# A change to a kernel

A Trainium2 kernel in raw Bass. Each change is traced through the code before it is run; then its result is given, and at the end why.

## The inputs

From the reference program:

~~~python
D_MODEL = 1024
BATCH = 1
SEQ = 256
DEPTH = 2
DEC_BATCH = 1
DEC_SEQ = 1024
PAST_LEN = 256
GRID_W = 64
N_HEADS = 16
HEAD_DIM = D_MODEL // N_HEADS
WIN_H = 8
WIN_W = 16
Q_BW = WIN_W
KEY_BW = 2 * WIN_W
CTX_QBLOCK = 128
D_FF = ((8 * D_MODEL // 3 + 255) // 256) * 256
N_BANDS = 16
PE_DIM = 1 + 2 * N_BANDS
FILT_W = 64
MOD_SHIFT = 0.05
DECAY_MIN = math.log(1e2) / 1.5
DECAY_MAX = math.log(1e2) / 0.3
N_HY = (DEPTH + 1) // 2
N_NA = DEPTH // 2
ALPHA = (2 * DEPTH) ** 0.25
BETA = (8 * DEPTH) ** -0.25
LN_EPS = 1e-5
kernel_name = "hyena_natten_deepnorm_dit_step"
_drawn_inputs = setup_inputs
def setup_inputs(seed: int = 0) -> dict:
    key = jax.random.key(seed)
    ks = iter(jax.random.split(key, 40))
    f32 = jnp.float32
    def nrm(shape, scale):
        return jax.random.normal(next(ks), shape, f32) * scale
    D = D_MODEL
    return {
        "x_prompt": nrm((BATCH, SEQ, D), 1.0),
        "x_sample": nrm((DEC_BATCH, DEC_SEQ, D), 1.0),
        "cache_k": nrm((DEC_BATCH, N_NA, N_HEADS, PAST_LEN, HEAD_DIM), 1.0),
        "cache_v": nrm((DEC_BATCH, N_NA, N_HEADS, PAST_LEN, HEAD_DIM), 1.0),
        "c": nrm((DEC_BATCH, D), 1.0),
        "c_ctx": nrm((D,), 1.0),
        "ada_w": nrm((DEPTH, D, 6 * D), 0.5 * D ** -0.5),
        "ada_b": nrm((DEPTH, 6 * D), 0.02),
        "ln1_g": 1.0 + nrm((DEPTH, D), 0.02),
        "ln1_b": nrm((DEPTH, D), 0.02),
        "ln2_g": 1.0 + nrm((DEPTH, D), 0.02),
        "ln2_b": nrm((DEPTH, D), 0.02),
        "ffn_w_in": nrm((DEPTH, D, 2 * D_FF), D ** -0.5),
        "ffn_w_out": nrm((DEPTH, D_FF, D), BETA * D_FF ** -0.5),
        "hy_w_in": nrm((N_HY, D, 3 * D), D ** -0.5),
        "hy_sconv_w": nrm((N_HY, 3, 3 * D), 3 ** -0.5),
        "hy_sconv_b": nrm((N_HY, 3 * D), 0.02),
        "hy_pe_w1": nrm((N_HY, PE_DIM, FILT_W), PE_DIM ** -0.5),
        "hy_pe_b1": nrm((N_HY, FILT_W), 0.02),
        "hy_pe_w2": nrm((N_HY, FILT_W, FILT_W), FILT_W ** -0.5),
        "hy_pe_b2": nrm((N_HY, FILT_W), 0.02),
        "hy_pe_w3": nrm((N_HY, FILT_W, 2 * D), FILT_W ** -0.5),
        "hy_sin_freq": 1.0 + nrm((N_HY, 2, FILT_W), 0.1),
        "hy_decay": jax.random.uniform(next(ks), (N_HY, 2 * D), f32, DECAY_MIN, DECAY_MAX),
        "hy_bias": nrm((N_HY, D), 1.0),
        "hy_w_out": nrm((N_HY, D, D), BETA * D ** -0.5),
        "na_w_qkv": nrm((N_NA, D, 3 * D), D ** -0.5),
        "na_rpb": nrm((N_NA, N_HEADS, 2 * WIN_H - 1, 2 * WIN_W - 1), 0.1),
        "na_w_out": nrm((N_NA, D, D), BETA * D ** -0.5),
    }
def setup_inputs(seed=0):
    import zlib
    import numpy as np
    out = dict(_drawn_inputs(seed))
    spreads = {}
    factors = {'cache_k': 8.0, 'cache_v': 7.547, 'na_rpb': 64.0}
    for name, (base, spread) in spreads.items():
        noise = np.random.default_rng([zlib.crc32(name.encode()), seed]).standard_normal(out[name].shape)
        drawn = base * np.exp(spread * noise) if base else spread * noise
        out[name] = __import__('jax').numpy.asarray(drawn.astype(out[name].dtype))
    for name, factor in factors.items():
        out[name] = (out[name] * factor).astype(out[name].dtype)
    return out
~~~

## The kernel

This version passes the check below. Parts that the changes do not touch are left out, as marked.

~~~python
import concourse.bass as bass
from concourse import mybir
from collections import namedtuple
from contextlib import ExitStack
import math
import numpy as np
F32 = mybir.dt.float32
F32R = mybir.dt.float32r
BF16 = mybir.dt.bfloat16
ALU = mybir.AluOpType
ACT = mybir.ActivationFunctionType
AX = mybir.AxisListType
D = 1024
# ... lines 14 to 20 left out
NH, HD = 16, 64
# ... lines 22 to 35 left out
def hyena_natten_step(nc, t):
    ctx = ExitStack()
    with ctx:
# ... lines 39 to 65 left out
        conv_p = par[:, 0:96].rearrange("p (t n) -> p t n", n=4)
        ln_p = par[:, 96:160].rearrange("p (s k) -> p s k", k=8)
        hb_p = par[:, 160:168]
        adab = par[:, 168:268]
        mod = sb("mod", [128, 100, 2])
        silc = sb("silc", [128, 8, 2])
# ... lines 72 to 74 left out
        base_a = (nc.sbuf_base + 31) // 32 * 32
# ... lines 76 to 90 left out
        def at(c, i=None, n=0):
            return c if i is None or n == 0 else i * n + c
        def load_entry(sp, c, src, i=None, n=0, width=1024):
# ... lines 94 to 119 left out
        def modulation(dve, done, layer, sc, sh, ln):
            m0 = layer * 48
            scale, shift = mod[:, m0 + sc * 8:m0 + sc * 8 + 8, :], mod[:, m0 + sh * 8:m0 + sh * 8 + 8, :]
            dve.tensor_scalar(aff[:, 0, :, :], scale, 1.0, None, ALU.add).then_inc(done, 1)
# ... lines 124 to 126 left out
            else:
                g = ln_p[:, ln, :].unsqueeze(2).to_broadcast([128, 8, 2])
                b = ln_p[:, ln + 1, :].unsqueeze(2).to_broadcast([128, 8, 2])
                dve.tensor_tensor(aff[:, 1, :, :], aff[:, 0, :, :], b, ALU.mult).then_inc(done, 1)
                dve.wait_ge(done, 2)
                dve.tensor_tensor(aff[:, 1, :, :], aff[:, 1, :, :], shift, ALU.add).then_inc(done, 1)
                dve.tensor_tensor(aff[:, 0, :, :], aff[:, 0, :, :], g, ALU.mult).then_inc(done, 1)
                dve.tensor_scalar(axs[:, :, :], ln_p[:, ln:ln + 2, :], ALPHA, None, ALU.mult).then_inc(done, 1)
            dve.wait_ge(done, 5)
        e0 = 0
        t_h, t_l = [x[:, :, :].rearrange("p k t -> p (k t)").rearrange("p (n d) -> p n d", n=10) for x in (a_h, a_l)]
        with stage() as st:
# ... lines 139 to 141 left out
            def place(name, at_byte, shape, dt=F32):
                return nc.alloc_sbuf_tensor_at(f"{name}_f", shape, dt, offset=at_byte).ap()
            X0, X1, REST = base, base + 40960, base + 81920
            pq_h = [place(f"pq_hi{b}", (X0, base_a)[b], [128, 10, 2, 256], F32R) for b in range(2)]
            pq_l = [place(f"pq_lo{b}", (X0, base_a)[b] + 20480, [128, 10, 2, 256], F32R) for b in range(2)]
            bas = [place(f"basis{b}", (X1, base_a + 40960)[b], [128, 5, 2, 1024], F32R) for b in range(2)]
            xs = [place(f"x_split{b}", (X0, X1)[b], [128, 4, 2, TOK], F32R) for b in range(2)]
            xr = [place(f"x_raw{b}", (X0, X1)[b], [128, 4, 2, TOK]) for b in range(2)]
            adw = place("ada_early", base_a, [128, 8, 1024])
            feats, arg, cyc, hd = [place(n, base_a + 61440 + 5120 * b, [p, TOK])
                                   for b, (n, p) in enumerate((("feats", PE_DIM), ("arg", FILT), ("cyc", FILT), ("hd", FILT)))]
            win = place("win", base_w + 8192, [128, 2, 2, 256])
            pq = place("pq", base_w + 12288, [128, 2, 2, 256])
            w3 = place("pe_w3", base_w + 16384, [FILT, 2, 2, 256])
            dec = place("dec", base_w + 20480, [128, 2, 2, 256])
            hd2 = place("hd2", REST, [FILT, TOK])
            gout = place("gout", REST + 5120, [128, 4, 2, 256])
            odd = place("odd", REST + 13312, [128, 2, 256])
            hdb = place("hdb", REST + 15360, [FILT, 2, 128])
            negt = place("negt", REST + 16384, [128, 10])
            cvec = place("cvec", REST + 16448, [128, 8, 2])
            w1 = place("pe_w1", REST + 16512, [PE_DIM, FILT])
            w2 = place("pe_w2", REST + 16768, [FILT, FILT])
# ... lines 165 to 171 stand in the diff
            m_in, c_in, hdb_ok, mlp_mm, arg_ok, dve_s, hd_ok = [
                sem(n, st) for n in ("m_in", "c_in", "hdb_ok", "mlp_mm", "arg_ok", "dve_s", "hd_ok")]
            f_w = [sem(f"f_w{b}", st) for b in range(2)]
            g_out = [sem(f"g_out{b}", st) for b in range(4)]
            ag_in = [sem(f"ag_in{b}", st) for b in range(4)]
            ar_in = [sem(f"ar_in{b}", st) for b in range(2)]
            x_in = [sem(f"x_in{k}", st) for k in range(KT)]
            dec_ok, pe_k, win_ok, ker_ok, pq_ok, ph_ok, pl_ok, dft, odd_ok, spec_ev, pe_c, mod_ok = [
# ... lines 180 to 188 stand in the diff
            ps_mlp = pg[1]
            def bank(s):
                return pg[0][:, s % 3 * 512:s % 3 * 512 + 512]
# ... lines 192 to 203 left out
            def _(sp):
# ... lines 205 to 213 left out
                def load_early(b):
                    sp.dma_start(adw[:, 2 * b:2 * b + 2, :],
                                 t["ada"][2 * b:2 * b + 2, :, :].rearrange("a p k -> p a k")).then_inc(ag_in[b], 16)
# ... lines 217 to 228 left out
                for s in range(40):
# ... lines 230 to 234 left out
                    if s == 30:
                        sp.wait_ge(dft, 30)
                        for k in range(4):
                            load_x(k)
                    if 32 <= s <= 35:
                        sp.wait_ge(dft, s)
# ... lines 241 to 245 left out
                    if 8 <= s <= 15:
# ... lines 247 to 251 left out
                        sp.dma_start(raw[:, m % 2, :], t["ada"][8 + m, :, :]).then_inc(ar_in[m % 2], 16)
                    if s == 20:
                        sp.wait_ge(pe_c, 16)
                        load_entry(sp, ei, wsrc(ei))
                        load_entry(sp, ei + 1, wsrc(ei + 1))
# ... lines 257 to 280 stand in the diff
            def _(pool):
                pool.memset(meanw[:, :], 1.0 / D)
                pool.memset(eps[:, :], EPS)
# ... lines 284 to 306 left out
                    pool.tensor_tensor(xk(k, 1), xr[k // 4][:, k % 4, 1, :], xk(k, 0).bitcast(F32),
                                       ALU.subtract).then_inc(xl_p, 1)
                split_lo(pool, ei)
# ... lines 310 to 316 stand in the diff
            def _(act):
                def basis_hi(j):
                    w = basis_width(j)
# ... lines 320 to 325 left out
                def window(g):
                    if g >= 2:
                        act.wait_ge(pq_ok, g - 1)
                    act.activation(win[:, g % 2, :, :], dec[:, g // 10 % 2, :, :], ACT.Exp,
                                   scale=negt[:, g % 10:g % 10 + 1]).then_inc(win_ok, 1)
                def pq_high(g):
# ... lines 332 to 334 left out
                    if g >= 20 and g % 10 == 0:
                        act.wait_ge(dft, g - 10)
                    act.activation(pq_h[g // 10 % 2][:, g % 10, :, :], pq[:, g % 2, :, :], ACT.Copy).then_inc(ph_ok, 1)
                def odd_half(s):
                    act.wait_ge(dft, s + 1)
# ... lines 340 to 342 left out
                def x_high(k):
# ... lines 344 to 346 left out
                    if k >= 4:
                        act.wait_ge(dft, 28 + k)
                    for p, (p0, p1) in enumerate(PARTS):
                        ins = act.activation(xk(k, 0)[:, p0:p1], xr[k // 4][:, k % 4, 1, p0:p1], ACT.Identity,
                                             scale=aff[:, 0, k, p:p + 1], bias=aff[:, 1, k, p:p + 1])
                    ins.then_inc(xh_ok, 1)
                act.wait_ge(c_in, 64)
                act.activation(silc[:, :, :], cvec[:, :, :], ACT.Silu).then_inc(hd_ok, 1)
# ... lines 355 to 385 left out
                    if q == 3:
                        for k in X_AFTER.get(j, ()):
                            x_high(k)
# ... lines 389 to 398 stand in the diff
                            split_hi(act, ei + 2 + j, i, 6)
                            if role == 2:
                                high(i, cc, 0)
                            act.wait_ge(w_used, i * 6 + (ei + j + 1))
                            if role == 0:
                                act.wait_ge(tr, 1 + i * 6 + 3 * cc)
                                dst = za
                            elif role == 1:
                                act.wait_ge(x0_out, 1 + i * 32 + 16 * cc)
                                dst = zb
                            else:
# ... lines 410 to 416 stand in the diff
                        high(i, cc, 2)
            @block.vector
            def _(dve):
                dve.wait_ge(m_in, 64)
                for layer, (b, q) in enumerate(((0, 2), (1, 3))):
                    dve.wait_ge(mlp_mm, layer + 1)
                    dve.tensor_scalar(arg[:, :], ps_mlp[0:FILT, 0:TOK], fcol[:, b:b + 1],
                                      fcol[:, q:q + 1], ALU.add, ALU.mult).then_inc(dve_s, 1)
                    dve.wait_ge(dve_s, 5 * layer + 1)
                    dve.tensor_scalar(cyc[:, :], arg[:, :], 1.0 / (2 * math.pi), MAGIC, ALU.mult,
                                      ALU.add).then_inc(dve_s, 1)
# ... lines 428 to 430 left out
                    dve.scalar_tensor_tensor(arg[:, :], cyc[:, :], -TWO_PI_HI, arg[:, :], ALU.mult,
                                             ALU.add).then_inc(dve_s, 1)
                    dve.wait_ge(dve_s, 5 * layer + 4)
                    dve.scalar_tensor_tensor(arg[:, :], cyc[:, :], -TWO_PI_LO, arg[:, :], ALU.mult,
                                             ALU.add).then_inc(dve_s, 1)
# ... lines 436 to 440 left out
                dve.sem_inc(spec_ev, 1)
                def generate(g):
# ... lines 443 to 445 left out
                    dve.scalar_tensor_tensor(ker, ker, 0.05, gbank(g), ALU.add, ALU.mult).then_inc(ker_ok, 1)
# ... lines 447 to 464 left out
                def x_low(k):
                    dve.wait_ge(xh_ok, k + 1)
                    r = xr[k // 4][:, k % 4, 1, :]
                    for p, (p0, p1) in enumerate(PARTS):
                        ins = dve.tensor_scalar(r[:, p0:p1], r[:, p0:p1], aff[:, 0, k, p:p + 1], aff[:, 1, k, p:p + 1],
                                                ALU.mult, ALU.add)
# ... lines 471 to 476 left out
                for s in range(40):
# ... lines 478 to 480 left out
                    if s == 20:
                        dve.wait_ge(pe_c, 16)
                        dve.tensor_tensor(mod[:, 0:16, :], pa[:, 0:32].rearrange("p (a b) -> p a b", b=2),
                                          adab[:, 0:16].unsqueeze(2).to_broadcast([128, 16, 2]), ALU.add).then_inc(mod_ok, 1)
# ... lines 485 to 490 left out
                dve.sem_inc(conv, 1)
                dve.sem_inc(tl_ok, 1)
# ... lines 493 to 514 stand in the diff
                                                               z[:, p0 + 1:p1], ALU.mult, ALU.add)
                            ins.then_inc(cst, 1)
                            dve.wait_ge(cst, i * 6 + (j + 1))
                            for n, (p0, p1) in enumerate(PARTS):
                                ins = dve.scalar_tensor_tensor(z[:, p0:p1 - 1], src[:, p0 + 1:p1], w[:, 0, 2:3],
                                                               z[:, p0:p1 - 1], ALU.mult, ALU.add)
                            ins.then_inc(conv, 1)
                            if role == 1:
                                dve.wait_ge(conv, 1 + i * 6 + (j + 1))
                                dve.tensor_tensor(zb[:, :], zb[:, :], za[:, :], ALU.mult).then_inc(s_ok, 1)
                                dve.wait_ge(s_ok, i * 2 + (cc + 1))
                                for p0, p1 in PARTS:
                                    h = (p1 - p0) // 2
                                    back = zb[:, p1 - 1:p0 + h - 1:-1]
# ... lines 529 to 536 stand in the diff
                    if m == 0:
                        pe.wait_ge(hd_ok, 1)
                    if m < 8:
# ... lines 540 to 544 left out
                    for k in range(8):
                        last = pe.matmul(pa[:, 2 * m:2 * m + 2], w[:, k * 128:k * 128 + 128], silc[:, k, :],
# ... lines 547 to 558 left out
                def transform(s):
# ... lines 560 to 562 left out
                    if s == 30:
                        pe.sem_inc(w_used, 10)
# ... lines 565 to 578 left out
                    last.then_inc(dft, 1)
# ... lines 580 to 594 left out
                for s in range(40):
                    if s < 30:
                        taps(10 + s)
                    transform(s)
# ... lines 599 to 605 stand in the diff
                    b0, b1, dst = TR[r]
                    for b in range(b0, b1):
# ... lines 608 to 623 stand in the diff
                            pe.wait_ge(w_split, i * 6 + (ei + j + 1))
                            if j >= 2:
                                pe.wait_ge(conv, 1 + i * 6 + (j - 1))
                            elif role < 2:
                                pe.wait_ge(conv, 1 + i * 6)
                            for k in range(KT):
                                if j == 0:
                                    x_done(pe, k)
                                if role == 2 and k == 7:
                                    pe.wait_ge(fold, i * 2 + (cc + 1))
                                    pe.wait_ge(tl_ok, 1 + i * 6 + (3 * cc - 1))
                                    transposes(0)
                                last = products(pe, ei + j, [(k, xk(k, 0), xk(k, 1), pg[j % 2])], CHUNKS,
# ... lines 637 to 647 stand in the diff
            gsl = sb("g_spec", [128, 2, 2, 512], F32, st)
            yb = sb("y_spec", [128, 2, 2, 512], F32, st)
            pr = sb("y_prod", [128, 2, 512], F32, st)
# ... lines 651 to 654 left out
            def rounds(step, eng):
                with eng.Fori(0, 3) as i:
# ... lines 657 to 661 left out
            def _(sp):
                sp.sem_inc(y_out[0], 1)
                sp.sem_inc(y_out[1], 1)
# ... lines 665 to 690 left out
            def _(pool):
                pool.sem_inc(y_ok, 1)
# ... lines 693 to 702 left out
            def _(dve):
                dve.sem_inc(pr_ok, 3)
                def step(f, i):
                    dve.wait_ge(w_used, at(e0 + min(f, 8) + 1, i, 2))
                    for hf in range(2):
# ... lines 708 to 715 left out
                        dve.tensor_tensor(pr[:, 1, :], p, gsl[:, hf, 1, :], ALU.mult).then_inc(pr_ok, 1)
# ... lines 717 to 740 left out
        with stage() as st:
# ... lines 742 to 790 left out
            def _(act):
# ... lines 792 to 799 left out
                def step(c, i):
# ... lines 801 to 810 left out
                    act.activation(a_h[:, bass.ds(at(c, i, 2), 1), :], yt[:, :].unsqueeze(1), ACT.Copy).then_inc(ah_ok, 1)
                rounds(step, act)
            @block.vector
            def _(dve):
                dve.sem_inc(al_ok, 2)
# ... lines 816 to 821 left out
                def step(c, i):
# ... lines 823 to 829 left out
                    dve.scalar_tensor_tensor(yt[:, :], sx[:, c % 2, 0:TOK], hb_p[:, bass.ds(at(c, i, 2), 1)],
                                             yt[:, :], ALU.mult, ALU.add).then_inc(yb2, 1)
                    dve.wait_ge(yb2, at(c + 1, i, 2))
                    dve.tensor_tensor(yt[:, :], yt[:, :], sx[:, c % 2, TOK:2 * TOK], ALU.mult).then_inc(g_ok, 1)
                    dve.wait_ge(g_ok, at(c + 1, i, 2))
                    dve.wait_ge(ah_ok, at(c + 1, i, 2))
                    dve.tensor_tensor(a_l[:, bass.ds(at(c, i, 2), 1), :], yt[:, :].unsqueeze(1),
                                      a_h[:, bass.ds(at(c, i, 2), 1), :].bitcast(F32), ALU.subtract).then_inc(al_ok, 1)
# ... lines 838 to 863 left out
        def stage_rest(layer, e0):
# ... lines 865 to 867 left out
            with stage() as st:
                base = nc.sbuf_base
                sb("arena", [128, 25344], F32, st)
                def place(name, at_byte, shape, dt=F32):
                    return nc.alloc_sbuf_tensor_at(f"{name}_l{layer}", shape, dt, offset=base + at_byte).ap()
# ... lines 873 to 875 left out
                cb = place("silu_c", 40960, [128, 2, 1024])
                sg = place("hid", 51200, [128, TOK])
                aw = place("ada_w", 56320, [128, 1024])
                hh = place("hid_hi", 60416, [128, 2, 2, TOK], F32R)
                hl = place("hid_lo", 80896, [128, 2, 2, TOK], F32R)
                aw2 = place("ada_w2", 60416, [128, 1024])
# ... lines 882 to 888 left out
                acc_a = sb("ada_acc", [128, 10, 2], F32, st)
# ... lines 890 to 895 left out
                cb_in, cb_ok, aw_in, ad_ok, aw_in2, ad_ok2, md_ok, md_r = [
                    sem(n, st) for n in ("cb_in", "cb_ok", "aw_in", "ad_ok", "aw_in2", "ad_ok2", "md_ok", "md_r")]
                aw_in = [aw_in, sem("aw_in1", st)]
# ... lines 899 to 915 left out
                def rounds(step_in, step_out, eng):
                    step_in(0, ef, None)
                    with eng.Fori(0, 5) as r:
# ... lines 919 to 922 left out
                def _(sp):
                    src = t["x"] if layer == 0 else x_d
                    def load_x(k):
                        sp.dma_start(xt[:, k, :], src[k, :, :]).then_inc(x_in[k], 16)
# ... lines 927 to 933 stand in the diff
                    for k in range(4, KT):
                        load_x(k)
                    if layer == 0:
                        sp.dma_start(cb0[:, :, :], t["crow"]).then_inc(cb_in, 16)
                        load_ada(0)
                        load_ada(1)
                    for m in range(7):
                        load_entry(sp, e0 + 3 + m, wsrc(e0 + 3 + m - wsh))
                        if layer == 0 and 1 <= m <= 3:
                            load_ada(2 * m)
# ... lines 944 to 950 stand in the diff
                            if layer == 0 and r is None and j == 1:
# ... lines 952 to 958 stand in the diff
                                    load_row(5 * (i - 1) + 2, r)
                                elif j < 3:
                                    load_row(5 * (i - 1) + 2 + j, r)
# ... lines 962 to 967 left out
                    if not last_layer:
                        for j in range(2):
                            load_entry(sp, eq + j, wsrc(eq + j - wsh))
                        sp.wait_ge(aw_in2, 16 * 51)
# ... lines 972 to 982 left out
                def _(pe):
                    def stat(ln, ci):
                        c0, c1 = CHUNKS[ORDER[ci]]
                        tiles = width(ci) // 128
# ... lines 987 to 1090 left out
                def _(act):
# ... lines 1092 to 1100 left out
                    def root(ln, ci):
                        w = width(ci) // 64
                        act.wait_ge(ln.cst, 4 * ci + 4)
                        act.activation(cd[:, 0:w], cv[:, 0:w], ACT.Sqrt, bias=eps[:, :]).then_inc(ln.sd, 1)
                    def modulate(ln, ci, ks):
                        c0, c1 = CHUNKS[ORDER[ci]]
                        p = int(c0 >= LS)
                        for k in ks:
                            q = 8 * ci + k
                            act.wait_ge(ln.xn, q + 1)
                            act.activation(a_h[:, k, c0:c1], xt[:, k, c0:c1], ACT.Identity,
                                           scale=aff[:, 0, k, p:p + 1], bias=aff[:, 1, k, p:p + 1]).then_inc(ln.hi, 1)
                            if q >= 2:
                                act.wait_ge(ln.lo, q - 1)
                            act.activation(xm[:, q % 2, 0:c1 - c0], xt[:, k, c0:c1], ACT.Identity,
                                           scale=aff[:, 0, k, p:p + 1], bias=aff[:, 1, k, p:p + 1]).then_inc(ln.xm_ok, 1)
# ... lines 1117 to 1122 left out
                    for k in range(KT):
                        act.wait_ge(x_in[k], 16)
                        if layer == 0:
                            act.activation(xt[:, k, :], xt[:, k, :], ACT.Copy, scale=ALPHA).then_inc(xs_ok, 1)
# ... lines 1127 to 1131 left out
                    if layer == 0:
                        act.wait_ge(cb_in, 16)
                        act.activation(cb0[:, :, :], cb0[:, :, :], ACT.Silu).then_inc(cb_ok, 1)
# ... lines 1135 to 1156 left out
                    def step_in(i, e, r):
                        for k in range(2):
# ... lines 1159 to 1161 left out
                            act.activation(sg[:, :], pg[0][:, 0:TOK], ACT.Silu).then_inc(silu, 1)
# ... lines 1163 to 1166 left out
                            if r is None:
# ... lines 1168 to 1170 left out
                                if layer == 0 and k == 0:
                                    act.wait_ge(cb_in, 32)
                                    act.activation(cb[:, :, :], cb[:, :, :], ACT.Silu).then_inc(cb_ok, 1)
# ... lines 1174 to 1197 left out
                def _(pool):
                    def add_x(ln, m, ci):
# ... lines 1200 to 1202 left out
                        if m:
# ... lines 1204 to 1207 left out
                            pool.tensor_tensor(s1[:, c0:c1], prev, xt[:, m, c0:c1], ALU.add).then_inc(ln.s1_ok, 1)
# ... lines 1209 to 1256 left out
                def _(dve):
                    def accumulate(ln, m, ci):
# ... lines 1259 to 1266 left out
                        dve.scalar_tensor_tensor(xt[:, m, c0:c1], bank(n, c1 - c0), mod[:, tile, p:p + 1],
                                                 xt[:, m, c0:c1], ALU.mult, ALU.add).then_inc(ln.acc, 1)
                    def add_square(ln, m, ci):
# ... lines 1270 to 1272 left out
                        if m:
# ... lines 1274 to 1276 left out
                            dve.tensor_tensor(s2[:, c0:c1], s2[:, c0:c1], sq[:, a % 2, 0:c1 - c0],
                                              ALU.add).then_inc(ln.s2_ok, 1)
                    def variance(ln, ci):
                        w = width(ci) // 64
                        dve.wait_ge(ln.stat, ci + 1)
                        dve.tensor_copy(cm[:, 0:2 * w], px[:, 512:512 + 2 * w]).then_inc(ln.cst, 1)
                        dve.wait_ge(ln.cst, 4 * ci + 1)
                        dve.tensor_tensor(cv[:, 0:w], cm[:, 0:w], cm[:, 0:w], ALU.mult).then_inc(ln.cst, 1)
                        dve.wait_ge(ln.cst, 4 * ci + 2)
                        dve.tensor_tensor(cv[:, 0:w], cm[:, w:2 * w], cv[:, 0:w], ALU.subtract).then_inc(ln.cst, 1)
                        dve.wait_ge(ln.cst, 4 * ci + 3)
                        dve.tensor_scalar(cv[:, 0:w], cv[:, 0:w], 0.0, None, ALU.max).then_inc(ln.cst, 1)
                    def inverse(ln, ci):
                        w = width(ci) // 64
                        tiles = w // 2
# ... lines 1292 to 1296 left out
                        dve.scalar_tensor_tensor(diag[:, 0:tiles, :], ident[:, :].unsqueeze(1).to_broadcast([128, tiles, 128]),
                                                 float(D), cr[:, 0:w:2].unsqueeze(2).to_broadcast([128, tiles, 128]),
                                                 ALU.mult, ALU.mult).then_inc(ln.dg, 1)
                    def normalise(ln, ci, k0):
# ... lines 1301 to 1308 left out
                        for k in (k0, k0 + 1):
                            dve.wait_ge(ln.xc, 8 * ci + k + 1)
                            dve.tensor_tensor(xt[:, k, c0:c1], xt[:, k, c0:c1], px[:, 512:512 + c1 - c0],
                                              ALU.mult).then_inc(ln.xn, 1)
                    def ada_row(n, w, vec, done, r=None):
                        for q in range(2):
                            if n or q or r is not None:
                                dve.wait_ge(done, at(2 * n + q + (r is not None), r, 20))
                            dve.tensor_tensor_reduce(out=px[:, :], in0=w[:, :], in1=vec[:, q, :], scale=1.0, scalar=0.0,
                                                     op0=ALU.mult, op1=ALU.add,
                                                     accum_out=acc_a[:, n, q:q + 1]).then_inc(done, 1)
# ... lines 1320 to 1322 left out
                    for m in range(6):
# ... lines 1324 to 1328 left out
                        if layer == 0 and 1 <= m <= 4:
                            for n in (2 * m - 2, 2 * m - 1):
                                if n == 0:
                                    dve.wait_ge(cb_ok, 1)
# ... lines 1333 to 1359 left out
                    def step_in(i, e, r):
                        for k in range(2):
                            if layer == 0 and r is not None:
# ... lines 1363 to 1368 left out
                                if i == 2 and k == 1:
                                    dve.wait_ge(ad_ok2, at(21, r, 20))
                                    tiles = bass.ds(at(48, r, 10), 10)
# ... lines 1372 to 1414 left out
        def stage_qkv(e0):
            with stage() as st:
# ... lines 1417 to 1509 left out
                def _(act):
# ... lines 1511 to 1515 left out
                    def tile(i, j, kind):
# ... lines 1517 to 1523 left out
                        act.activation(zf[:, j, :], pg[j][:, 0:TOK], ACT.Copy,
                                       scale=1.0 if kind else -HD ** -0.5).then_inc(zf_ok, 1)
# ... lines 1526 to 1618 left out
        with stage() as st:
# ... lines 1620 to 1669 left out
            def views(a, i, g):
                hh, j, _ = unit(2 * g)
                rows = slice(64 * hh, 64 * hh + 64)
# ... lines 1673 to 1686 left out
            def _(sp):
                def load_qk(pair, hh):
                    rows = slice(64 * hh, 64 * hh + 64)
                    for hl in range(2):
                        for half in range(2):
                            sp.dma_start(qq[64 * half:64 * half + 64, hh, hl, :].bitcast(F32),
                                         q_d[hl, pair, rows, :]).then_inc(kq_in[hh], 16)
                    for hl in range(2):
                        sp.dma_start(kk[64 * hl:64 * hl + 64, hh, :].bitcast(F32),
                                     k_d[hl, pair, rows, :]).then_inc(kq_in[hh], 16)
# ... lines 1697 to 1744 left out
            def _(pe):
# ... lines 1746 to 1807 left out
                def prologue():
                    pe.sem_inc(pv_mm, PV0)
# ... lines 1810 to 1823 left out
            def _(act):
                def exps(i, u):
                    p, q = pb[:, u % U % 3, 0:width(u)], stat[:, u % 4, :]
                    act.wait_ge(sm_ok, unit_at(i, u + 1))
                    act.activation(p, p, ACT.Exp, scale=-1.0, bias=q[:, 0:1], accum_out=q[:, 1:2]).then_inc(p_exp, 1)
# ... lines 1829 to 1867 left out
            def _(pool):
# ... lines 1869 to 1881 left out
                def norm(i, u):
                    p = pb[:, u % U % 3, 0:width(u)]
                    pool.wait_ge(rr_ok, unit_at(i, u + 1))
                    pool.sem_inc(turn, 1)
                    pool.tensor_scalar(p, p, stat[:, u % 4, 2:3], 1.0, ALU.mult, ALU.mult).then_inc(pn_ok, 1)
# ... lines 1887 to 1902 left out
            def _(dve):
                def minima(i, u):
# ... lines 1905 to 1913 left out
                    dve.sem_inc(turn_v, 1)
                    dve.tensor_tensor_reduce(out=pb[:, u % U % 3, 0:w], in0=ps_s[u % 2][:, 0:w], in1=bm[:, u % 2, 0:w],
                                             scale=1.0, scalar=3.0e38, op0=ALU.add, op1=ALU.min,
                                             accum_out=stat[:, u % 4, 0:1]).then_inc(sm_ok, 1)
# ... lines 1918 to 1934 left out
                def prologue():
                    dve.sem_inc(ol_ok, OL0)
# ... lines 1937 to 1963 left out
def host_layout(inputs):
# ... lines 1965 to 1967 left out
    def cols(v):
        return v.reshape(-1, 128).T
    def entry(w):
        return w.reshape(-1, 128, 128).transpose(1, 0, 2).reshape(128, -1)
# ... lines 1972 to 1976 left out
    out["x"] = np.concatenate([g["x_sample"][0], g["x_prompt"][0]], 0).T.reshape(KT, 128, TOK)
    out["cvec"] = np.stack([g["c"][0], g["c_ctx"]], -1).reshape(8, 128, 2).transpose(1, 0, 2)
    conv = np.concatenate([g["hy_sconv_w"][0], g["hy_sconv_b"]], 0).reshape(4, 3, 8, 128)[:, [1, 2, 0]]
    conv = conv.transpose(3, 2, 1, 0).reshape(128, 96)
    ln = np.stack([g[n][l] for l in range(2) for n in ("ln1_g", "ln1_b", "ln2_g", "ln2_b")]).reshape(8, 8, 128)
# ... lines 1982 to 1989 stand in the diff
    out["fcol"] = np.stack([g["hy_pe_b1"][0], g["hy_pe_b2"][0], g["hy_sin_freq"][0, 0], g["hy_sin_freq"][0, 1]], 1)
    out["pe_w3"] = g["hy_pe_w3"][0].reshape(FILT, 2, 4, 256).transpose(2, 0, 1, 3)
    out["dec"] = np.broadcast_to(g["hy_decay"][0].reshape(2, 4, 256).transpose(1, 0, 2)[:, None], (4, 128, 2, 256))
    feats, negt = [], []
    for n in (LS, LP):
        order = np.concatenate([np.arange(0, n, 2), np.arange(1, n, 2)])
# ... lines 1996 to 1998 left out
        feats.append(np.concatenate([tt, np.cos(bands * w), np.sin(bands * w)], -1)[order].T)
        negt.append(cols(-tt[order, 0]))
    out["feats"], out["negt"] = np.concatenate(feats, 1), np.concatenate(negt, 1)
# ... lines 2002 to 2007 left out
    for a in range(4):
        for fn in (np.cos, np.sin):
            n = np.concatenate([np.arange(0, LS, 2), np.arange(1, LS, 2)])
# ... lines 2011 to 2034 left out
    def tiles(w):
# ... lines 2036 to 2082 left out
~~~

## The check

Each version is built for the chip and then run in the instruction-level simulator with its race detector on. The run must end, and the outputs must be finite and agree with the reference within bounds. A version can fail by a data race, a semaphore race, a deadlock, NaN or inf, wrong values, a read of memory that it has not written, or a refusal by the build. The simulator fills memory that was never written with NaN and refuses most reads of bytes that still belong to an earlier tile.

## Change 1, to the kernel above

~~~diff
--- before.py
+++ after.py
@@ -165,7 +165,11 @@
             fcol = place("fcol", REST + 17024, [FILT, 4])
             za = place("za", REST, [128, TOK])
             zb = place("zb", REST + 5120, [128, TOK])
-            awr = place("ada_raw", REST + 10240, [128, 2, 1024])
+            cb = place("silu_c", REST + 10240, [128, 2, 1024])
+            acc_a = place("ada_acc", REST + 18432, [128, 24, 2])
+            tail = [place(f"t_tail{b}", base_a + 40960 * b, [128, 10, D]) for b in range(2)]
+            awr = [tail[b][:, 0:8, 896:1024] for b in range(2)]
+            junk = tail[0][:, 0:8, 768:896]
             pg = [st.enter_context(nc.psum_tensor(f"ps_in{g}", [128, 1536], F32)) for g in range(2)]
             pt = st.enter_context(nc.psum_tensor("ps_tr", [128, 512], F32))
             pa = st.enter_context(nc.psum_tensor("ps_ad", [128, 512], F32))
@@ -180,9 +184,9 @@
                 sem(n, st) for n in ("dec_ok", "pe_k", "win_ok", "ker_ok", "pq_ok", "ph_ok", "pl_ok", "dft", "odd_ok", "spec_ev",
                                  "pe_c", "mod_ok")]
             coef, xh_ok, xm_ok, xl_p, xl_v = [sem(n, st) for n in ("coef", "xh_ok", "xm_ok", "xl_p", "xl_v")]
-            z_ok, conv, cst, s_ok, fold, tr, th_ok, tl_ok, s_out, x0_out, a_in, pe_a, ad_ok = [
+            z_ok, conv, cst, s_ok, fold, tr, th_ok, tl_ok, s_out, x0_out, a_in, cb_in, cb_ok, ad_ok = [
                 sem(n, st) for n in ("z_ok", "conv", "cst", "s_ok", "fold", "tr", "th_ok", "tl_ok", "s_out", "x0_out",
-                                 "a_in", "pe_a", "ad_ok")]
+                                 "a_in", "cb_in", "cb_ok", "ad_ok")]
             a_in = [a_in, sem("a_in1", st)]
             block = st.enter_context(nc.Block())
             TR = ((0, 4, pt), (4, 8, pt), (8, 10, pa))
@@ -257,24 +261,30 @@
                 for b in range(4):
                     sp.wait_ge(g_out[b], 320)
                 sp.sem_inc(x0_out, 1)
-                def load_ada(m, i=None):
-                    sp.dma_start(awr[:, m % 2, :], t["ada"][at(16 + m, i, 6), :, :]).then_inc(a_in[m % 2], 16)
+                def load_ada(n):
+                    if n >= 2:
+                        sp.wait_ge(ad_ok, 2 * n - 2)
+                    sp.dma_start(awr[n % 2], t["ada_t"][n, :, :].rearrange("p (a k) -> p a k", k=128)).then_inc(a_in[n % 2], 16)
+                sp.wait_ge(dft, 40)
+                sp.dma_start(cb[:, :, :], t["crow"]).then_inc(cb_in, 16)
                 load_ada(0)
                 load_ada(1)
-                with sp.Fori(0, 4) as i:
+                for i in range(4):
                     for cc in range(2):
                         for role in range(3):
                             j = 3 * cc + role
                             load_entry(sp, ei + 2 + j, wsrc(i * 6 + (ei + 2 + j)), i, 6)
-                            sp.wait_ge(pe_a, 1 + i * 6 + (j + 1))
-                            load_ada(j + 2, i)
+                            if i < 3:
+                                for n in ((2, 3), (4,), ())[role]:
+                                    if 8 * i + 4 * cc + n < 24:
+                                        load_ada(8 * i + 4 * cc + n)
                             if role == 2:
                                 sp.wait_ge(s_ok, i * 2 + (cc + 1))
                                 sp.dma_start(s_d[i * 2 + cc, :, :], zb[:, :]).then_inc(s_out, 16)
                         sp.wait_ge(conv, 1 + i * 6 + (3 * cc + 3))
                         sp.dma_start(x0_d[i * 2 + cc, :, :], zb[:, :]).then_inc(x0_out, 16)
-                for n in range(2):
-                    sp.wait_ge(a_in[n], 16 * 13)
+                        if 8 * i + 4 * cc + 5 < 24:
+                            load_ada(8 * i + 4 * cc + 5)
                 sp.wait_ge(s_out, 128)
                 sp.wait_ge(x0_out, 1 + 128)
             @block.gpsimd
@@ -310,7 +320,7 @@
                 split_lo(pool, ei + 1)
                 for k in range(0, KT, 2):
                     x_low(k)
-                with pool.Fori(0, 4) as i:
+                for i in range(4):
                     for j in range(6):
                         split_lo(pool, ei + 2 + j, i, 6)
             @block.scalar
@@ -389,10 +399,12 @@
                 def high(i, cc, r):
                     b0, b1, src = TR[r]
                     act.wait_ge(tr, 1 + i * 6 + (3 * cc + r + 1))
-                    act.activation(t_h[:, b0:b1, bass.ds(i * 256 + 128 * cc, 128)],
+                    act.activation(t_h[:, b0:b1, slice(i * 256 + 128 * cc, i * 256 + 128 * cc + 128)],
                                    src[:, 0:128 * (b1 - b0)].rearrange("p (b c) -> p b c", c=128),
                                    ACT.Copy).then_inc(th_ok, 1)
-                with act.Fori(0, 4) as i:
+                act.wait_ge(cb_in, 16)
+                act.activation(cb[:, :, :], cb[:, :, :], ACT.Silu).then_inc(cb_ok, 1)
+                for i in range(4):
                     for cc in range(2):
                         for role in range(3):
                             j = 3 * cc + role
@@ -410,7 +422,7 @@
                                 act.wait_ge(s_out, i * 32 + (16 * cc + 16))
                                 act.wait_ge(fold, i * 2 + (cc + 1))
                                 dst = zb
-                            tile = conv_p[:, bass.ds(i * 6 + j, 1), :]
+                            tile = conv_p[:, i * 6 + j:i * 6 + j + 1, :]
                             act.activation(dst[:, :], pg[j % 2][:, 0:TOK], ACT.Identity,
                                            scale=tile[:, 0, 1:2], bias=tile[:, 0, 3:4]).then_inc(z_ok, 1)
                         high(i, cc, 1)
@@ -493,22 +505,28 @@
                 def low(i, cc, r):
                     b0, b1, src = TR[r]
                     dve.wait_ge(th_ok, i * 6 + (3 * cc + r + 1))
-                    cs = bass.ds(i * 256 + 128 * cc, 128)
+                    cs = slice(i * 256 + 128 * cc, i * 256 + 128 * cc + 128)
                     dve.tensor_tensor(t_l[:, b0:b1, cs], src[:, 0:128 * (b1 - b0)].rearrange("p (b c) -> p b c", c=128),
                                       t_h[:, b0:b1, cs].bitcast(F32), ALU.subtract).then_inc(tl_ok, 1)
-                with dve.Fori(0, 4) as i:
+                def ada_rows(tiles):
+                    for n in tiles:
+                        if n == 0:
+                            dve.wait_ge(cb_ok, 1)
+                        dve.wait_ge(a_in[n % 2], 16 * (n // 2) + 16)
+                        for q in range(2):
+                            if n or q:
+                                dve.wait_ge(ad_ok, 2 * n + q)
+                            dve.tensor_tensor_reduce(out=junk, in0=awr[n % 2], in1=cb[:, q, :].rearrange("p (a k) -> p a k", k=128),
+                                                     scale=1.0, scalar=0.0, op0=ALU.mult, op1=ALU.add,
+                                                     accum_out=acc_a[:, n, q:q + 1]).then_inc(ad_ok, 1)
+                for i in range(4):
                     for cc in range(2):
                         for role in range(3):
                             j = 3 * cc + role
                             if role == 2:
                                 low(i, cc, 0)
-                                dve.wait_ge(pe_a, 1 + i * 6 + (3 * cc + 3))
-                                tiles = bass.ds(i * 6 + (16 + 3 * cc), 3)
-                                dve.tensor_tensor(mod[:, tiles, :], pa[:, 0:6].rearrange("p (a b) -> p a b", b=2),
-                                                  adab[:, tiles].unsqueeze(2).to_broadcast([128, 3, 2]),
-                                                  ALU.add).then_inc(ad_ok, 1)
                             z, src = (za, zb, zb)[role], pg[j % 2]
-                            w = conv_p[:, bass.ds(i * 6 + j, 1), :]
+                            w = conv_p[:, i * 6 + j:i * 6 + j + 1, :]
                             dve.wait_ge(z_ok, i * 6 + (j + 1))
                             for n, (p0, p1) in enumerate(PARTS):
                                 ins = dve.scalar_tensor_tensor(z[:, p0 + 1:p1], src[:, p0:p1 - 1], w[:, 0, 0:1],
@@ -529,8 +547,17 @@
                                     dve.tensor_tensor(za[:, p0:p0 + h], zb[:, p0:p0 + h], back, ALU.add)
                                     ins = dve.tensor_tensor(za[:, p0 + h:p1], zb[:, p0:p0 + h], back, ALU.subtract)
                                 ins.then_inc(fold, 1)
+                            if i < 3 and role < 2:
+                                n = 8 * i + 4 * cc
+                                ada_rows(range(n, n + 2) if role == 0 else range(n + 2, n + 3))
                         low(i, cc, 1)
                         low(i, cc, 2)
+                        if i < 3:
+                            ada_rows(range(8 * i + 4 * cc + 3, 8 * i + 4 * cc + 4))
+                        if i == 3 and cc == 0:
+                            dve.wait_ge(ad_ok, 48)
+                            dve.tensor_tensor(mod[:, 16:40, :], acc_a[:, :, :],
+                                              adab[:, 16:40].unsqueeze(2).to_broadcast([128, 24, 2]), ALU.add)
             @block.tensor
             def _(pe):
                 def early_tile(m):
@@ -599,7 +626,6 @@
                     if 11 <= s <= 18:
                         early_tile(s - 3)
                 pe.sem_inc(tr, 1)
-                pe.sem_inc(pe_a, 1)
                 pe.wait_ge(spec_ev, 41)
                 pe.wait_ge(mod_ok, 1)
                 def transposes(r):
@@ -608,16 +634,7 @@
                         last = pe.transpose(dst[:, (b - b0) * 128:(b - b0) * 128 + 128], za[:, b * 128:b * 128 + 128],
                                             ident[:, :])
                     last.then_inc(tr, 1)
-                def ada_tile(i, cc, n):
-                    m = 3 * cc + n
-                    if n == 0:
-                        pe.wait_ge(tl_ok, 1 + i * 6 + 3 * cc)
-                    pe.wait_ge(a_in[m % 2], i * 48 + (16 * (m // 2) + 16))
-                    for k in range(8):
-                        last = pe.matmul(pa[:, 2 * n:2 * n + 2], awr[:, m % 2, k * 128:k * 128 + 128],
-                                         silc[:, k, :], start=k == 0, stop=k == 7)
-                    last.then_inc(pe_a, 1)
-                with pe.Fori(0, 4) as i:
+                for i in range(4):
                     for cc in range(2):
                         for role in range(3):
                             j = 3 * cc + role
@@ -637,11 +654,8 @@
                                                 k == 0, k == KT - 1)
                                 if k == KT - 1:
                                     last.then_inc(w_used, 1)
-                                if k == 3:
-                                    ada_tile(i, cc, role)
                         pe.wait_ge(tl_ok, 1 + i * 6 + (3 * cc + 1))
                         transposes(1)
-                        pe.wait_ge(ad_ok, i * 2 + (cc + 1))
                         transposes(2)
         e0 = E_FILT + E_IN
         with stage() as st:
@@ -927,7 +941,7 @@
                     def load_ada(n):
                         if n >= 2:
                             sp.wait_ge(ad_ok, 2 * n - 2)
-                        sp.dma_start((aw, aw2)[n % 2][:, :], t["ada_t"][n, :, :]).then_inc(aw_in[n % 2], 16)
+                        sp.dma_start((aw, aw2)[n % 2][:, :], t["ada_t"][24 + n, :, :]).then_inc(aw_in[n % 2], 16)
                     for k in range(4):
                         load_x(k)
                     load_entry(sp, e0 + 2, wsrc(e0 + 2 - wsh))
@@ -944,7 +958,7 @@
                             load_ada(2 * m + 1)
                     def load_row(n, r):
                         sp.wait_ge(ad_ok2, at(2 * n + 1, r, 20))
-                        sp.dma_start(aw[:, :], t["ada_t"][at(8 + n, r, 10), :, :]).then_inc(aw_in2, 16)
+                        sp.dma_start(aw[:, :], t["ada_t"][at(32 + n, r, 10), :, :]).then_inc(aw_in2, 16)
                     def step_in(i, e, r):
                         for j in range(4):
                             load_entry(sp, e + 2 + j, wsrc(at(e + 2 + j - wsh, r, 12)), r, 12)
@@ -952,7 +966,7 @@
                                 sp.wait_ge(n1.stat, 3)
                                 sp.dma_start(cb[:, :, :], t["crow"]).then_inc(cb_in, 16)
                                 sp.wait_ge(ad_ok, 16)
-                                sp.dma_start(aw[:, :], t["ada_t"][8, :, :]).then_inc(aw_in2, 16)
+                                sp.dma_start(aw[:, :], t["ada_t"][32, :, :]).then_inc(aw_in2, 16)
                             elif layer == 0 and r is not None:
                                 if j == 0:
                                     load_row(5 * (i - 1) + 1, r)
@@ -1982,8 +1996,8 @@
     out["par"] = np.concatenate([conv, ln.transpose(2, 0, 1).reshape(128, 64), cols(g["hy_bias"][0]),
                                  cols(g["ada_b"].reshape(-1)), np.zeros((128, 4), f)], 1)
     out["ident"] = np.eye(128, dtype=f)
-    out["ada"] = g["ada_w"][0].reshape(8, 128, 48, 128).transpose(2, 1, 0, 3).reshape(48, 128, 1024)
-    rows = np.concatenate([g["ada_w"][0][:, 5120:], g["ada_w"][1]], 1).T.reshape(56, 128, 1024)
+    out["ada"] = g["ada_w"][0][:, :2048].reshape(8, 128, 16, 128).transpose(2, 1, 0, 3).reshape(16, 128, 1024)
+    rows = np.concatenate([g["ada_w"][0][:, 2048:], g["ada_w"][1]], 1).T.reshape(80, 128, 1024)
     out["ada_t"] = np.concatenate([rows, np.zeros((3, 128, 1024), f)])
     out["crow"] = np.broadcast_to(np.stack([g["c"][0], g["c_ctx"]]), (128, 2, 1024))
     out["pe_w1"], out["pe_w2"] = g["hy_pe_w1"][0], g["hy_pe_w2"][0]
~~~

### Trace

1. Hunks in order.
 - Placement: `awr` leaves REST+10240. `cb` takes REST+10240, `acc_a` takes REST+18432, `tail[0..1]` sit at base_a and base_a+40960, `awr[b]` is columns 896:1024 of blocks 0:8 of each tail, and `junk` is columns 768:896 of tail 0.
 - Semaphores: `pe_a` goes, `cb_in` and `cb_ok` come.
 - SP: `load_ada(n)` reads `ada_t`, waits on `ad_ok`, the loop is unrolled, and the closing `a_in` waits go.
 - Pool: unrolled.
 - ACT: slices replace `bass.ds`, a Silu of `cb` is added, and the loop is unrolled.
 - DVE: `ada_rows` replaces the read of `pa`, and one add writes `mod[:, 16:40, :]`.
 - PE: `ada_tile` and its waits go, and `transposes(2)` loses its `ad_ok` wait.
 - stage_rest: `ada_t` indices move by 24.
 - Host: `ada` shrinks to 16 tiles and `ada_t` grows to 80+3.

2. Host values. Columns 2048: of layer 0 are 4096, plus 6144 of layer 1, which makes 10240 = 80*128 rows. Row tile n is layer-0 output tile 16+n. For n = 0..23 this gives tiles 16..39, matching `mod[:, 16:40, :]` and `adab[:, 16:40]`. The later stage starts at 24, which is tile 40; the old index 0 was column 5120, also tile 40. Row 32 is column 0 of layer 1, tile 48, where old row 8 was. The early users of `ada` read `8 + m` with m up to 7, and `2 * b` up to 7: the maximum is 15, inside 16. Each partition holds one output feature with 1024 inputs, and `crow` holds c on every partition, so the dot product along the free dimension is right. `cb` is silu'd before use, as `silc` was.

3. Placement bytes. `cb` is 2*1024*4 = 8192 bytes, REST+10240..18432, exactly the old `awr` range. `acc_a` is 24*2*4 = 192 bytes, up to REST+18624. `zb` ends at REST+10240, so it does not touch `cb`. The arena's size in this stage is in left-out lines, so whether 18624 lies inside cannot be shown. The old code reached 18432; the growth is 192 bytes.

4. Who still uses the bytes under `cb`? They are the upper part of `gout` (5120..13312), `odd`, `hdb`, `negt`, `cvec`, `w1`, `w2` and `fcol`. SP issues the load after `sp.wait_ge(g_out[b], 320)` for each b and `sp.wait_ge(dft, 40)`. The first covers the stores out of `gout`, hence its producers reading `odd`. The second covers the PE reads of `hdb` and, through the pq chain, the windows' reads of `negt`. `cvec` and the MLP weights feed those same chains. Closed.

5. Who still uses the bytes under `tail`? `pq_h[1]` and `pq_l[1]` lie at base_a, 20480 bytes each; `bas[1]` at base_a+40960; `adw`, `feats`, `arg`, `cyc` and `hd` are early. `dft` reaches 40 on the last of 40 transforms, after every PE read of pq and bas. `load_ada(0)` and `load_ada(1)` come after that wait, and `junk` is first written after `cb_ok`, hence after the same wait. Closed by `sp.wait_ge(dft, 40)`.

6. Does `tail` collide with `t_h` and `t_l`, which view `a_h` and `a_l`? `high` and `low` write columns i*256+128*cc. At i=0, cc=0 these are 0..127; at i=2, cc=1 they are 640..767. `junk` at 768 is reached only at i=3, cc=0, and `awr` at 896 only at i=3, cc=1. The last `ada_rows` call is n=23 at i=2, cc=1. ACT's `high(3, 0, 0)` waits for tr 1+18+1 = 20, from `transposes(0)`, which waits for `fold` 7, which DVE raises after row 23 in its FIFO order. DVE's own `low(3, 0, 0)` comes behind the same chain. The regions therefore hold scratch first and are fully overwritten with real data later: blocks 0:8 are inside the 0:10 that the three TR ranges write.

7. SP load schedule with base n = 8i+4cc. Before the loop: 0 and 1. At role 0: n+2, n+3; at role 1: n+4; at the end: n+5.
 - First (n=0): 2, 3, 4, 5.
 - Middle (n=8): 10, 11, 12, 13.
 - Last (n=20): 22 and 23; 24 and 25 fail `< 24`.
 Every row 0..23 is loaded once. DVE consumes n, n+1 after role 0, n+2 after role 1, and n+3 after the lows.

8. Slot reuse and thresholds. Loading m waits `ad_ok` 2m-2, which means rows 0..m-2 are read twice each: loading 2 waits 2, loading 13 waits 24, loading 23 waits 44. Only one DMA per slot is in flight, so `a_in[n % 2]` at 16*(n//2)+16 is exact: row 0 waits 16, row 12 waits 112, row 23 waits 192. DVE's wait `2 * n + q` orders each write of `junk` after the last: 1 for (0,1), 47 for (23,1).

9. Can the new SP waits deadlock? At role 0 SP issues entry ei+2+j first, then waits for row n (2n+2) and row n+1 (2n+4). DVE reaches those after role 0's convolution, which needs PE on an entry loaded two ahead and ACT's `split_hi(act, ei + 2 + j, i, 6)` on the entry just issued. At role 1 SP waits 2n+6, row n+2, which DVE runs after `fold`; nothing there needs the role 2 entry. At the end SP waits 2n+8, row n+3, behind `low(i, cc, 2)`; that needs `transposes(2)` and ACT's `high(i, cc, 2)`, and the role 2 entry and the `s_d` store have been issued. Next-half entries are needed only afterwards. No cycle.

10. ACT's new wait `cb_in` 16 sits before its loop. SP reaches that load after g_out and dft 40, to which ACT's share was issued earlier in its own order. The in-place Silu then raises `cb_ok`, which DVE awaits at n == 0. Closed.

11. PE lost `pe.wait_ge(ad_ok, ...)` before `transposes(2)` into `pa`. What keeps `pa` from being overwritten while the preceding half reads it? `transposes(1)` waits tl_ok 1+i*6+3cc+1. At cc=1, i=0 that is 5: the seed plus four lows, the third being `low(0, 0, 2)`. At i=1, cc=0 it is 8: seven lows, the sixth being `low(0, 1, 2)`. `low` itself waits `th_ok`, so ACT's read is finished too. At the first trip, `pe.wait_ge(mod_ok, 1)` covers the DVE read of `pa[:, 0:32]`. No other use of `pa` remains in this loop.

12. Legality of the reduce. Output, both inputs and accumulator are F32 in SBUF, all start at partition 0, shapes [128,8,128] for the output and both inputs and [128,1] for the accumulator; the Trainium skill's page on DVE scalar operands, raw-bit mode, write accounting and state across instructions names three 3-D patterns for the two-tensor layout. `accum_out` writes each `acc_a` cell before any read. The add waits `ad_ok` 48, which is a semaphore wait between producer and consumer on the Vector engine, as the VectorE page warns is needed.

13. The `mod` add has no increment. Its printed readers of tiles 16..39 are in later stages, and later DVE operations of this block carry increments (`conv`, `tl_ok`) on the FIFO queue. The block's closing lines are not printed. The in-loop code does not read these tiles.

14. Unrolling: `at(c, i, n)` gives i*n+c for integers; slices equal the old `bass.ds` ranges. Removed `pe_a` waits on SP guarded only `awr`; entry slots have `load_entry`'s own waits, whose lines are left out. The dropped final `a_in` waits are replaced by DVE consuming each load.

15. Weighing. No printed line leads to a fault. The riskiest new access is `junk` and `awr` inside the bytes of `t_h` and `t_l`; it is closed by `sp.wait_ge(dft, 40)` at the start and by the `if i < 3` guard with the `fold` chain at the end. The residual doubts are the 192 bytes of `acc_a` against an unseen arena size and the unseen body of `load_entry`. The forecast is a pass.

Verdict before the run: it passes the check (chance of passing: 83 in 100).

### Result

The version passed the check. It also gave the right result on a Trainium2 chip.

## Why change 1 passed

A near version deadlocked:

~~~text
DeadlockException: Deadlock detected!
simulate(): machine quiescent with 58 timeline(s) still parked — deadlock:
  core 0 I-1682: parked on SemWait { wait: SyncWait { sync_type: semaphore, id: 149, ant_name: Some("z_ok_64"), wait_mode: sem_ge_imm, wait_value: Some(3), wait_reg: None }, receive_overhead_ns: 7 }
  core 0 I-304: parked on SemWait { wait: SyncWait { sync_type: semaphore, id: 162, ant_name: Some("ad_ok_77"), wait_mode: sem_ge_imm, wait_value: Some(8), wait_reg: None }, receive_overhead_ns: 0 }
[cut]
~~~

From that version to this one:

~~~diff
--- before.py
+++ after.py
@@ -276,5 +276,5 @@
                             load_entry(sp, ei + 2 + j, wsrc(i * 6 + (ei + 2 + j)), i, 6)
                             if i < 3:
-                                for n in ((2, 3), (4,), (5,))[role]:
+                                for n in ((2, 3), (4,), ())[role]:
                                     if 8 * i + 4 * cc + n < 24:
                                         load_ada(8 * i + 4 * cc + n)
@@ -284,4 +284,6 @@
                         sp.wait_ge(conv, 1 + i * 6 + (3 * cc + 3))
                         sp.dma_start(x0_d[i * 2 + cc, :, :], zb[:, :]).then_inc(x0_out, 16)
+                        if 8 * i + 4 * cc + 5 < 24:
+                            load_ada(8 * i + 4 * cc + 5)
                 sp.wait_ge(s_out, 128)
                 sp.wait_ge(x0_out, 1 + 128)
~~~

The fragile place is where SP issues `load_ada(8 * i + 4 * cc + 5)`. For n = 5 it waits for `ad_ok` 2*5-2 = 8, the end of row 3, and DVE runs row 3 only after role 2's convolution and `low(i, cc, 2)`. That convolution needs `z_ok` 3, and ACT raises it only after `act.wait_ge(s_out, i * 32 + (16 * cc + 16))`, since role 2 overwrites `zb`, which the store to `s_d` reads.

In the near version `(5,)` stood in role 2's tuple, ahead of that store in SP's program order. SP then parked on `ad_ok` 8 with the store unissued, so `s_out` stayed below 16, ACT never raised `z_ok` to 3, and DVE never reached row 3. The message shows waits of 3 on `z_ok_64` and 8 on `ad_ok_77`. Assigning them to DVE and SP, with ACT between them on `s_out`, is likely: the printed part names no engines.

Here role 2's tuple is `()`, and the load follows both the `s_d` and `x0_d` stores, so nothing row 3 needs lies behind its wait. The rule comes from the code: an in-order queue must issue whatever feeds a wait before it blocks on that wait.

The trace in hindsight. The forecast was right. Step 9 decided it: it placed the 2n+8 wait behind "the role 2 entry and the `s_d` store", the order the near version broke, though without spelling out ACT's `s_out` wait. Step 3 left the arena size open, and step 14 rested on the unseen body of `load_entry`; the pass shows neither fails in this version. Step 13 left the block's closing lines unseen; the pass reports no race on `mod`.

To carry over. When a prefetch with a reuse wait is added to a queue that also issues stores, trace what must run before its semaphore reaches the waited value, and check that no store still behind it in that queue is part of that chain.
